# A change to a kernel

A Trainium2 kernel in Tile. Each change is traced through the code before it is run; then its result is given, and at the end why.

## The inputs

From the reference program:

~~~python
D_MODEL = 1024
BATCH = 1
SEQ = 256
DEPTH = 2
CHUNK = 64
N_EVEN = (DEPTH + 1) // 2
N_ODD = DEPTH // 2
EPS = 1e-6
NEG_INF = -1e30
FOX_HEADS = 8
FOX_HEAD_DIM = 64
FOX_WIDTH = FOX_HEADS * FOX_HEAD_DIM
Q_BLOCK = 2 * CHUNK
POOL_WINDOWS = (2, 4, 8, 16)
POOL_GROUPS = 4
POOL_GROUP_DIM = 128
POOL_WIDTH = POOL_GROUPS * POOL_GROUP_DIM
EVEN_IN_WIDTH = 3 * FOX_WIDTH + FOX_HEADS + POOL_WIDTH
EVEN_MIX_WIDTH = FOX_WIDTH + POOL_WIDTH
SSM_WIDTH = D_MODEL
SSM_GROUP = 16
SSM_GROUPS = SSM_WIDTH // SSM_GROUP
SSM_STATE = 64
DT_MIN = 1e-3
DT_MAX = 1e-1
D_FF = 2816
N_EXPERTS = 8
TOP_K = 2
kernel_name = "hybrid_fox_pool_s5_moe_trunk"
~~~

The reference program's inputs, by name, type and shape:

~~~text
x: float32 [1, 256, 1024]
even_mix_norm: float32 [1, 1024]
even_w_in: float32 [1, 1024, 2056]
even_b_forget: float32 [1, 8]
even_w_pool: float32 [1, 4, 128, 128]
even_pool_scale: float32 [1, 512]
even_w_out: float32 [1, 1024, 1024]
even_ffn_norm: float32 [1, 1024]
even_ffn_w1: float32 [1, 1024, 2816]
even_ffn_w3: float32 [1, 1024, 2816]
even_ffn_w2: float32 [1, 2816, 1024]
odd_mix_norm: float32 [1, 1024]
odd_w_in: float32 [1, 1024, 1024]
ssm_a_re: float32 [1, 64, 64]
ssm_a_im: float32 [1, 64, 64]
ssm_log_dt: float32 [1, 64]
ssm_b_re: float32 [1, 64, 64, 16]
ssm_b_im: float32 [1, 64, 64, 16]
ssm_c_re: float32 [1, 64, 16, 64]
ssm_c_im: float32 [1, 64, 16, 64]
ssm_d: float32 [1, 1024]
odd_w_glu_a: float32 [1, 1024, 1024]
odd_w_glu_b: float32 [1, 1024, 1024]
odd_moe_norm: float32 [1, 1024]
router_w: float32 [1, 1024, 8]
router_b: float32 [1, 8]
expert_w1: float32 [1, 8, 1024, 2816]
expert_w3: float32 [1, 8, 1024, 2816]
expert_w2: float32 [1, 8, 2816, 1024]
final_norm: float32 [1024]
~~~

## The kernel

This version passes the check below. Parts that the changes do not touch are left out, as marked.

~~~python
from contextlib import ExitStack
import concourse.bass as bass
from concourse import mybir
F32 = mybir.dt.float32
F32R = mybir.dt.float32r
BF16 = mybir.dt.bfloat16
I32 = mybir.dt.int32
U32 = mybir.dt.uint32
AF = mybir.ActivationFunctionType
OP = mybir.AluOpType
AX = mybir.AxisListType
PSUM = bass.MemoryType.PSUM
D = 1024
T = 256
KC = 8
DFF = 2816
NBLK = DFF // 256
NE = 8
EPS = 1e-6
NEG = -1e30
# ... lines 21 to 27 stand in the diff
    nc = tc.nc
    ve, sc, gp, pe = nc.vector, nc.scalar, nc.gpsimd, nc.tensor
    def ap(t, off, dims):
        return bass.AP(tensor=t.tensor, offset=t.offset + off, ap=dims)
    def f32(a):
        return a.bitcast(F32)
    def tpool(name, bufs=1, **kw):
        return tc.tile_pool(name=name, bufs=bufs, reuse_waits="tile", **kw)
    es = ExitStack()
    def pool(name, bufs=1, **kw):
        return es.enter_context(tpool(name, bufs, **kw))
    with es:
        const = pool("const")
        rawp = pool("raw", bufs=3)
        hip = pool("hi", bufs=6)
        ps_y = pool("psy", bufs=4, space=PSUM)
        ps_p = pool("psp", bufs=2, space=PSUM)
        ps_t = pool("pst", bufs=2, space=PSUM)
        def ytile():
            return ps_y.tile([128, 512], F32, name="y", tag="y")
        def ptile():
            return ps_p.tile([128, 512], F32, name="p", tag="p")
        def ttile():
            return ps_t.tile([128, 512], F32, name="t", tag="t")
        def after(*ins):
            e = ExitStack()
            for i in ins:
                e.enter_context(tc.issue_after(i.ins))
            return e
        ring = {"pools": [rawp] * 3, "i": 0}
        def raw_tile():
            p = ring["pools"][ring["i"] % len(ring["pools"])]
            ring["i"] += 1
            return p.tile([128, 2048], F32, name="raw", tag="raw")
        def load(w, i):
            r = raw_tile()
            nc.sync.dma_start(out=r, in_=ap(w, i * 128 * 2048, [[2048, 128], [1, 2048]]))
            return r
        ring2 = {"pools": [hip] * 6, "i": 0}
        class Halves:
            def __init__(self):
                self.a = []
# ... lines 70 to 73 left out
        def split(r, n=1):
            h, lo = Halves(), Halves()
            w = 1024 // n
            for k in range(2):
                p = ring2["pools"][ring2["i"] % len(ring2["pools"])]
                ring2["i"] += 1
                h.a.append(p.tile([128, 1024], F32R, name="hi", tag="hi"))
                lo.a.append(p.tile([128, 1024], F32R, name="lo", tag="lo"))
                for i in range(0, 1024, w):
                    c = slice(i, i + w)
                    d = slice(k * 1024 + i, k * 1024 + i + w)
                    sc.copy(h.a[k][:, c], r[:, d])
                    ve.tensor_sub(lo.a[k][:, c], r[:, d], f32(h.a[k][:, c]))
            return h, lo
        def mm3(o, lh, ll, rh, rl, start, stop):
            pe.matmul(o, lh, rh, start=start, stop=False)
            pe.matmul(o, lh, rl, start=False, stop=False)
            pe.matmul(o, ll, rh, start=False, stop=stop)
        xt = const.tile([128, 2, D], F32, name="xt")
        for tb in range(2):
            nc.sync.dma_start(out=xt[:, tb], in_=ap(x, tb * 128 * D, [[D, 128], [1, D]]))
        pk = const.tile([128, NPAR], F32, name="pk")
        nc.scalar.dma_start(out=pk, in_=ap(par, 0, [[NPAR, 128], [1, NPAR]]))
        gcol, bfg, prm = pk[:, 0:36], pk[:, 36:37], pk[:, 37:165].rearrange("p (a b) -> p a b", a=4)
# ... lines 98 to 100 left out
        ii = const.tile([128, 128], I32, name="ii")
        gp.iota(ii, pattern=[[1, 128]], base=0, channel_multiplier=-1)
        ident = const.tile([128, 128], F32, name="ident")
        iid = ve.tensor_scalar(ident, ii, 0.0, None, op0=OP.is_equal)
# ... lines 105 to 110 left out
        def keep_clock(n, *behind):
            with after(*behind):
                t = ttile()
                for _ in range(n):
                    pe.matmul(t[:, 0:128], ident, ident, start=True, stop=True)
        keep_clock(20)
        small = pool("small", bufs=1)
        def rms(src, junk):
# ... lines 119 to 122 left out
            i1 = ve.tensor_scalar(v, ssq, 1.0 / D, EPS, op0=OP.mult, op1=OP.add)
            r = small.tile([128, 2], F32, name="r", tag="r")
            return r, (i0, i1, gp.tensor_tensor(r, v, mhalf, op=OP.pow))
        def rms1(src, junk):
# ... lines 127 to 129 left out
            ve.tensor_scalar(v, ssq, 1.0 / D, EPS, op0=OP.mult, op1=OP.add)
            r = small.tile([128, 1], F32, name="r1", tag="r1")
            rms1.last = gp.tensor_tensor(r, v, mhalf[:, 0:1], op=OP.pow)
            return r
        def make_hT(src, gi, hh, hl, perm=False, tb_first=True, bank=ttile, parts=(0, 1)):
            for a in parts:
                for b in range(2):
                    t = bank()
                    blk = [(4 * b + k, a) for k in range(4)] if tb_first else \
                        [(4 * a + 2 * b + k // 2, k % 2) for k in range(4)]
                    for i, (kc, tb) in enumerate(blk):
                        pe.transpose(t[:, i * 128:(i + 1) * 128], src[:, tb, kc * 128:(kc + 1) * 128], ident)
                    w = 128 if tb_first else 256
                    low = []
                    for i in range(0, 512, w):
                        kc, tb = blk[i // 128]
                        g = gcol[:, gi * 8 + kc:gi * 8 + kc + 1]
                        sl = slice(tb * 128, tb * 128 + w)
# ... lines 148 to 152 left out
                        la = sc.activation(dh, s, AF.Copy, scale=g)
                        low.append((dl, s, g, f32(dh)))
                    for dl, s, g, dh in low:
                        last = la, ve.scalar_tensor_tensor(dl, s, g, dh, op0=OP.mult, op1=OP.subtract)
            return last
        mag = const.tile([128, 32], F32, name="mag")
        u = const.tile([128, 2, 32], F32, name="u")
        def s5_angles(q):
# ... lines 161 to 168 left out
            ve.tensor_scalar(kk, th_, 1.0 / (2 * PI), RND, op0=OP.mult, op1=OP.add)
            ve.tensor_scalar(kk, kk, RND, None, op0=OP.subtract)
            for cst in (6.28125, 0.0019350051879882812, 3.019916e-07):
                ve.scalar_tensor_tensor(th_, kk, -cst, th_, op0=OP.mult, op1=OP.add)
# ... lines 173 to 176 left out
            ve.scalar_tensor_tensor(th_, th_, -1.0, th_, op0=OP.mult, op1=OP.max)
            sc.activation(u[:, 0], th_, AF.Sin, scale=-1.0, bias=hpi)
        with ExitStack() as e0:
# ... lines 180 to 182 left out
            sel_i = a0.tile([128, 4, 8], I32, name="sel_i")
            gp.iota(sel_i, pattern=[[-32, 4], [-1, 8]], base=0, channel_multiplier=1)
            sel = a0.tile([128, 4, 8], F32, name="sel")
            ve.tensor_scalar(sel, sel_i, 0.0, None, op0=OP.is_equal)
            asel = a0.tile([128, 4], F32, name="asel")
            ve.tensor_reduce(asel, sel, axis=AX.X, op=OP.add)
# ... lines 189 to 191 left out
            ve.tensor_scalar(cneg, asel, -1.0, None, op0=OP.mult)
            msel = a0.tile([128, 8], F32, name="msel")
            ve.tensor_add(msel, sel[:, 1], sel[:, 3])
            nsel = a0.tile([128, 8], F32, name="nsel")
            ve.tensor_add(nsel, sel[:, 0], sel[:, 2])
# ... lines 197 to 201 left out
            ve.tensor_copy(identb, ident)
            cnt_i = a0.tile([128, 16], I32, name="cnt_i")
            gp.iota(cnt_i, pattern=[[1, 16]], base=1, channel_multiplier=0)
            invc = a0.tile([128, 4, 256], F32, name="invc")
            for g, w in enumerate((2, 4, 8, 16)):
                gp.memset(invc[:, g, 16:], 1.0 / w)
                ve.tensor_scalar(invc[:, g, 0:16], cnt_i, float(w), None, op0=OP.min)
# ... lines 209 to 213 left out
            xn = a0.tile([128, 2, D], F32, name="xn", tag="b8")
            with after(iid):
                for tb in range(2):
                    r0 = rms1(xt[:, tb], xn[:, tb])
                    xs_ = ve.tensor_scalar(xn[:, tb], xt[:, tb], r0, None, op0=OP.mult)
            h0h = a0.tile([128, KC, T], F32R, name="h0h")
            h0l = a0.tile([128, KC, T], F32R, name="h0l")
            la0 = make_hT(xn, 0, h0h, h0l, tb_first=False, bank=ytile)
            wfb = wfr.unsqueeze(2).to_broadcast([128, 8, 4, 8])
            with after(xs_):
                sc.copy(wfh[:, :, :, 0:8], wfb)
                ve.tensor_sub(wfl[:, :, :, 0:8], wfb, f32(wfh[:, :, :, 0:8]))
            def proj_T(i0):
                banks = None
                for s in range(2):
                    h, lo = split(load(wt, T_IN + i0 + s))
                    if banks is None:
                        banks = [ytile(), ytile()]
# ... lines 232 to 299 left out
            for s in range(2):
                h, lo = split(load(wt, T_IN + 6 + s))
# ... lines 302 to 379 left out
            for nb in range(2):
                ob = None
                for s in (1, 0):
                    h, lo = split(load(wt, T_OUT + 2 * nb + s))
# ... lines 384 to 394 left out
        gu = [None]
        def ffn_in(A, hh, hl, ntb, rs, ru):
            gs = []
            for tb in range(ntb):
                p = ptile()
                sl = slice(tb * 128, tb * 128 + 128)
                for s in range(2):
                    h, lo = A[s]
                    for k in range(4):
                        kc = 4 * s + k
                        mm3(p, hh[:, kc, sl], hl[:, kc, sl], h[:, k * 512:(k + 1) * 512],
                            lo[:, k * 512:(k + 1) * 512], kc == 0, kc == 7)
                g1 = gu[0].tile([128, 256], F32, name="g1", tag="g1")
                sc.activation(g1, p[:, 0:256], AF.Silu, scale=rs[:, tb:tb + 1])
                ve.scalar_tensor_tensor(g1, p[:, 256:512], ru[:, tb:tb + 1], g1, op0=OP.mult, op1=OP.mult)
                gs.append(g1)
            return gs
        def ffn_T(gs):
            ntb = len(gs)
            w = 128 * ntb
            t = ttile()
            v = t[:, 0:2 * w].rearrange("p (f t) -> p f t", f=2)
            for f in range(2):
                for tb in range(ntb):
                    i0 = pe.transpose(v[:, f, tb * 128:(tb + 1) * 128], gs[tb][:, f * 128:(f + 1) * 128], ident)
            th = gu[0].tile([128, 2, w], F32R, name="th", tag=f"th{ntb}", bufs=2)
            tl = gu[0].tile([128, 2, w], F32R, name="tl", tag=f"tl{ntb}", bufs=2)
            ffn_T.last = i0, sc.copy(th, v), ve.tensor_sub(tl, v, f32(th[:]))
            return th, tl
        def ffn_out(ys, th, tl, B, first, last, fs=(0, 1), tbs=None):
            h, lo = B
            n = len(ys)
            if n == 1 and last:
                for nb in range(2):
                    for f in range(2):
                        c = f * D + nb * 512
                        mm3(ys[0][nb], th[:, f], tl[:, f], h[:, c:c + 512], lo[:, c:c + 512], first and f == 0, f == 1)
                return
            for f, tb in ([(f, tb) for tb in tbs or range(n) for f in fs] if last else
                          [(f, tb) for f in fs for tb in tbs or range(n)]):
                sl = slice(tb * 128, tb * 128 + 128)
                for nb in range(2):
                    c = f * D + nb * 512
                    mm3(ys[tb][nb], th[:, f, sl], tl[:, f, sl], h[:, c:c + 512], lo[:, c:c + 512],
                        first and f == 0, last and f == 1)
# ... lines 440 to 462 left out
        with ExitStack() as e1:
# ... lines 464 to 467 left out
            la = make_hT(xt, 1, h1h, h1l)
# ... lines 469 to 481 left out
            def prep():
                with ExitStack() as e2:
# ... lines 484 to 603 left out
                    tab = pool("tab", 1, side="right")
                    rc = tab.tile([128, 32, 64], F32, name="rc", tag="t0")
                    rs_ = tab.tile([128, 32, 64], F32, name="rs_", tag="t1")
                    U = tab.tile([128, 32, 2, 32], F32, name="U", tag="t2")
# ... lines 608 to 623 left out
            ys = None
            prev = None
            for b in range(NBLK):
                with after(*((rsq, rv) if b == 1 else ())):
                    A = [split(load(wt, T_FFN + 3 * b + s)) for s in range(2)]
                gs = ffn_in(A, h1h, h1l, 2, r1, r1)
                if ys is None:
                    ys = [[ytile(), ytile()] for _ in range(2)]
                if prev is not None:
                    B = split(load(wt, T_FFN + 3 * b - 1))
                    if b == NBLK - 1:
                        ffn_out(ys, *prev, B, False, False, (0,))
                        nxt = ffn_T(gs)
                        ffn_out(ys, *prev, B, False, False, (1,))
                    else:
                        ffn_out(ys, *prev, B, b == 1, False)
                        nxt = ffn_T(gs)
                else:
                    nxt = ffn_T(gs)
                prev = nxt
# ... lines 644 to 652 left out
            def add(tb):
# ... lines 654 to 656 left out
            B = split(load(wt, T_FFN + 3 * NBLK - 1))
# ... lines 658 to 664 left out
            la = make_hT(xt, 2, h2h, h2l, perm=True, parts=(0,))
            ffn_out(ys, *prev, B, False, True, (1,), (1,))
            add(1)
            la = make_hT(xt, 2, h2h, h2l, perm=True, parts=(1,))
        tab, rc, rs_, U = tabs
# ... lines 670 to 674 left out
        def s5_in(gI):
# ... lines 676 to 690 left out
            sb_ = rs_[:, P4].unsqueeze(1).to_broadcast([128, 2, 4, 64])
            t1 = f3a.tile([128, 2, 4, 64], F32, name="t1", tag="t1")
            t2 = f3a.tile([128, 2, 4, 64], F32, name="t2", tag="t2")
            ve.tensor_mul(t1, ev, cb_)
            ve.tensor_mul(t2, ev, sb_)
            ep = f3a.tile([128, 2, 256], F32, name="ep", tag="ep")
            gp.tensor_add(ep[:, 0].rearrange("p (a c) -> p a c", a=4), t1[:, 0], t2[:, 1])
            ve.tensor_sub(ep[:, 1].rearrange("p (a c) -> p a c", a=4), t1[:, 1], t2[:, 0])
            dv = dc.rearrange("p a c -> p (a c)")
            for i in range(2):
                ve.tensor_tensor_scan(ep[:, i], dv, ep[:, i], 0.0, op0=OP.mult, op1=OP.add)
            zv = ep.rearrange("p i (a c) -> p i a c", a=4)
            t3 = f3a.tile([128, 2, 4, 64], F32, name="t3", tag="t1")
            t4 = f3a.tile([128, 2, 4, 64], F32, name="t4", tag="t2")
# ... lines 705 to 711 left out
        with e5:
            identp = f4.tile([128, 4, 32], F32, name="identp")
            ve.tensor_copy(identp, ident.rearrange("p (c j) -> p j c", j=4))
            uu = f4.tile([128, 2, D], F32, name="uu")
            with after(*la):
                r2, _ = rms(xt, uu[:, 0])
# ... lines 718 to 720 left out
            for nb in range(2):
                W = W0
                if nb:
                    with after(*la):
                        W = [split(load(wt, T_ODD + 2 * nb + s)) for s in range(2)]
                ub = [ytile(), ytile()]
                for tb in range(2):
                    sl = slice(tb * 128, tb * 128 + 128)
                    for s in range(2):
                        h, lo = W[s]
                        for k in range(4):
                            kc = 4 * s + k
                            mm3(ub[tb], h2h[:, kc, sl], h2l[:, kc, sl], h[:, k * 512:(k + 1) * 512],
                                lo[:, k * 512:(k + 1) * 512], kc == 0, kc == 7)
                    if nb == 1:
                        ins.append(s5_in(tb))
                if nb == 0:
                    t = ttile()
                    pe.matmul(t[:, 0:2], identp.rearrange("p a b -> p (a b)"), r2, start=True, stop=True)
                    ve.tensor_copy(r2p, t[:, 0:2])
                for tb in range(2):
                    o = uu[:, tb, nb * 512:nb * 512 + 512]
                    sc.activation(o, ub[tb], AF.Copy, scale=r2p[:, tb:tb + 1])
                    ve.transpose(U[:, nb * 16:nb * 16 + 16, tb], o.rearrange("p (a c) -> p a c", c=32))
        gpool = e8.enter_context(tpool("gpool", 1, side="right"))
        gh = gpool.tile([128, KC, T], F32R, name="gh")
        gl = gpool.tile([128, KC, T], F32R, name="gl")
        with ExitStack() as e4:
            f3 = e4.enter_context(tpool("f3", 1))
            def s5_mm(gI, um, xs):
                P4 = slice(4 * gI, 4 * gI + 4)
                w3 = (f3 if gI % 2 else f3a).tile([128, 8, 4, 2, 16], F32, name="w3", tag="w3", bufs=1)
                for g2 in range(2):
                    sc.activation(w3[:, :, :, g2], Wu[:, P4, :, 1:5].rearrange("p a i j h -> p (a i) j h"), AF.Copy,
                                  scale=cm[:, g2:g2 + 1])
                yb = ttile()
# ... lines 757 to 763 left out
                gg = f3.tile([64, 4, 4, 32], F32, name="gg", tag="gg", bufs=2)
# ... lines 765 to 767 left out
            def s5_T(gI, gg):
                t = ttile()
                for j in range(4):
                    pe.transpose(t[:, j * 64:(j + 1) * 64], gg[:, j].rearrange("p a n -> p (a n)"), ident[0:64, 0:64])
# ... lines 772 to 774 left out
                sc.copy(hv, tv)
                ve.tensor_sub(lv, tv, f32(hv))
            def glu(bk, W, kc, tb=(0, 1)):
                h, lo = W
                k = kc % 4
                for b in tb:
                    sl = slice(b * 128, b * 128 + 128)
                    mm3(bk[b], gh[:, kc, sl], gl[:, kc, sl], h[:, k * 512:(k + 1) * 512],
                        lo[:, k * 512:(k + 1) * 512], kc == 0, kc == 7)
            def glu_out(bk, nb, sgp):
                for tb in range(2):
# ... lines 786 to 788 left out
                    o = xt[:, tb, nb * 512:nb * 512 + 512]
                    ve.tensor_add(o, o, sg)
            def glu0(kc):
                if kc % 4 == 0:
                    glu0.W = [split(load(wt, T_GLU + 2 * wi + kc // 4)) for wi in range(2)]
                if kc == 0:
                    glu0.bk = [[ytile(), ytile()] for _ in range(2)]
                for wi in range(2):
                    glu(glu0.bk[wi], glu0.W[wi], kc)
            for gI in range(8):
                if gI + 1 >= len(ins) and gI < 7:
                    ins.append(s5_in(gI + 1))
# ... lines 801 to 808 left out
        raw2 = pool("raw2", bufs=NR2)
        ring["pools"] = [rawp] * 3 + [raw2] * NR2
        ring["i"] = 0
        hi2 = pool("hi2", bufs=NH2) if NH2 else None
        ring2["pools"] = [hip] * 6 + [hi2] * NH2
        ring2["i"] = 0
        rt = pool("rt")
        upp = rt.tile([128, 128], BF16, name="upp")
        ve.tensor_scalar(upp, ii, 0.0, None, op0=OP.is_gt)
        onb = rt.tile([128, 128], BF16, name="onb")
        ve.memset(onb, 1.0)
        rw = rt.tile([128, KC, NE], F32, name="rw")
        for kc in range(KC):
            ve.tensor_scalar(rw[:, kc], rw0[:, kc], gcol[:, 24 + kc:25 + kc], None, op0=OP.mult)
        ssq = rt.tile([128, 5], F32, name="ssq")
        v = rt.tile([128, 2], F32, name="v")
        r3 = rt.tile([128, 2], F32, name="r3")
        lps = [ptile(), ptile()]
        e9 = ExitStack()
        rq = e9.enter_context(tpool("rq", 1))
        ioSi = rq.tile([128, 128], I32, name="ioSi", tag="sq")
        gp.iota(ioSi, pattern=[[1, 128]], base=0, channel_multiplier=0)
        ioS = rt.tile([128, 128], F32, name="ioS")
        ve.tensor_copy(ioS, ioSi)
        def route_T(tb, c0, n, i):
            src = xt[:, tb, c0 * 128:(c0 + n) * 128]
            t = ttile()
            for k in range(n):
                pe.transpose(t[:, k * 128:(k + 1) * 128], src[:, k * 128:(k + 1) * 128], ident)
            hT = rq.tile([128, 4, 128], F32, name="hT", tag="hT", bufs=2)
            ve.tensor_copy(hT[:, 0:n], t[:, 0:n * 128].rearrange("p (k t) -> p k t", k=n))
            junk = rq.tile([128, 512], BF16, name="sq", tag="sq")
            sc.activation(junk[:, 0:n * 128], src, AF.Square, accum_out=ssq[:, i:i + 1])
            return hT
        def route_mm(tb, c0, n, hT):
            for k in range(n):
                i = pe.matmul(lps[tb][:, 0:NE], hT[:, k], rw[:, c0 + k], start=c0 + k == 0, stop=c0 + k == KC - 1)
            return i
        xh = tab.tile([128, 2, D], F32R, name="xh", tag="t0")
        xl = tab.tile([128, 2, D], F32R, name="xl", tag="t1")
        def xsplit(e, tb, c0):
            cs = slice(c0 * 128, c0 * 128 + 512)
            sc.copy(xh[:, tb, cs], xt[:, tb, cs])
            e.tensor_sub(xl[:, tb, cs], xt[:, tb, cs], f32(xh[:, tb, cs]))
        def ssum(o, i, n, add):
            ve.scalar_tensor_tensor(o, ssq[:, i:i + n], 1.0 / D, add, op0=OP.mult, op1=OP.add)
        bk = [[ytile(), ytile()] for _ in range(2)]
        for s in range(2):
            W = split(load(wt, T_GLU + 4 + s))
            for tb in range(2):
                for k in range(4):
                    glu(bk[0], W, 4 * s + k, (tb,))
        for tb in range(2):
# ... lines 862 to 864 left out
        W = [split(load(wt, T_GLU + 6 + s)) for s in range(2)]
        for tb in range(2):
            xsplit(ve, tb, 0)
        for tb in range(2):
            sg = rq.tile([128, 512], F32, name="sg", tag=f"sg{tb}")
            isg = sc.activation(sg, bk[0][tb], AF.Sigmoid)
            if tb:
                with after(isg):
                    preload(AF.Exp)
            for kc in range(8):
                glu(bk[1], W[kc // 4], kc, (tb,))
                if tb and kc == 4:
                    hT0 = route_T(0, 4, 4, 2)
            for h in range(tb + 1):
                w = 512 // (tb + 1)
                cs = slice(h * w, h * w + w)
                ve.tensor_mul(sg[:, cs], bk[1][tb][:, cs], sg[:, cs])
                o = xt[:, tb, 512 + h * w:512 + h * w + w]
                ve.tensor_add(o, o, sg[:, cs])
        ir0 = route_mm(0, 4, 4, hT0)
        ssum(v[:, 0:1], 2, 1, v[:, 0:1])
        gp.tensor_tensor(r3[:, 0:1], v[:, 0:1], mhalf[:, 0:1], op=OP.pow)
        keep_clock(KW[3], ir0)
        for h in range(2):
            hT1 = route_T(1, 4 + 2 * h, 2, 3 + h)
            ssum(v[:, 1:2], 3 + h, 1, v[:, 1:2])
            irm = route_mm(1, 4 + 2 * h, 2, hT1)
        keep_clock(KW[0], irm)
        rpow = gp.tensor_tensor(r3[:, 1:2], v[:, 1:2], mhalf[:, 0:1], op=OP.pow)
        xsplit(gp, 0, 4)
        with after(rpow):
            xsplit(gp, 1, 4)
# ... lines 897 to 902 stand in the diff
        m8 = f6.tile([128, 2, 8], F32, name="m8")
        oh = f6.tile([128, 2, 2, NE], F32, name="oh")
        mskb = f6.tile([128, 2, NE], BF16, name="mskb")
        big = f6.tile([128, 2, NE], F32, name="big")
        for tb in range(2):
            ve.scalar_tensor_tensor(lg[:, tb], lps[tb][:, 0:NE], r3[:, tb:tb + 1], rb,
                                    op0=OP.mult, op1=OP.add)
            ve.max(m8[:, tb], lg[:, tb])
            i8 = f6.tile([128, 8], U32, name=f"i8{tb}")
            ve.max_index(i8, m8[:, tb], lg[:, tb])
            idf = f6.tile([128, 2], F32, name=f"idf{tb}")
            ve.tensor_copy(idf, i8[:, 0:2])
            for k in range(2):
                ve.tensor_scalar(oh[:, tb, k], ioS[:, 0:NE], idf[:, k:k + 1], None, op0=OP.is_equal)
            ve.tensor_add(mskb[:, tb], oh[:, tb, 0], oh[:, tb, 1])
            ve.tensor_scalar(big[:, tb], mskb[:, tb], -1000.0, 1000.0, op0=OP.mult, op1=OP.add)
        t = ttile()
        pe.matmul(t[:, 0:8], upp, mskb[:, 0], start=True, stop=True)
        irm = pe.matmul(t[:, 8:16], onb, mskb[:, 0], start=True, stop=False)
        pe.matmul(t[:, 8:16], upp, mskb[:, 1], start=False, stop=True)
        pe.matmul(t[:, 16:24], onb, mskb[:, 0], start=True, stop=False)
        irm2 = pe.matmul(t[:, 16:24], onb, mskb[:, 1], start=False, stop=True)
        keep_clock(KW[1], irm)
# ... lines 926 to 936 stand in the diff
            gexp = sc.activation(gt[:, :, 1], gt[:, :, 1], AF.Exp)
            with after(gexp):
                preload(AF.Silu)
            ve.tensor_scalar(gt[:, :, 0], gt[:, :, 1], 1.0, None, op0=OP.add)
            ve.reciprocal(gt[:, :, 0], gt[:, :, 0])
            ve.tensor_mul(gt[:, :, 1], gt[:, :, 1], gt[:, :, 0])
            for tb in range(2):
                comb = rg[:, tb, 1:]
# ... lines 945 to 1004 stand in the diff
                pe.transpose(t[:, tb * 128:(tb + 1) * 128], f32(P[:, tb]), ident)
            sc.copy(PT.rearrange("p a b -> p (a b)"), t[:, 0:256])
# ... lines 1007 to 1020 stand in the diff
            oo = raw_tile().rearrange("p (a b) -> p a b", a=2)
            junk = raw_tile()
            def norm():
                fs = small.tile([128, 2, 2], F32, name="fs", tag="fs")
                fr = small.tile([128, 2], F32, name="fr", tag="fr")
                ve.memset(fr, EPS)
                def part(tb, nb):
                    sc.activation(junk[:, 0:512], xt[:, tb, nb * 512:nb * 512 + 512], AF.Square,
                                  accum_out=fs[:, tb, nb:nb + 1])
                    r = fr[:, tb:tb + 1]
                    ve.scalar_tensor_tensor(r, fs[:, tb, nb:nb + 1], 1.0 / D, r, op0=OP.mult, op1=OP.add)
                    if nb:
                        gp.tensor_tensor(r, r, mhalf[:, 0:1], op=OP.pow)
                def gain(tb, nb):
                    cs = slice(nb * 512, nb * 512 + 512)
                    ve.tensor_mul(oo[:, tb, cs], xt[:, tb, cs], fnb[:, cs])
                def store(tb):
                    for nb in range(2):
                        o = oo[:, tb, nb * 512:nb * 512 + 512]
                        r = fr[:, tb:tb + 1]
                        if nb:
                            sc.activation(o, o, AF.Copy, scale=r)
                        else:
                            ve.tensor_scalar(o, o, r, None, op0=OP.mult)
                        nc.sync.dma_start(out=ap(out, tb * 128 * D + nb * 512, [[D, 128], [1, 512]]), in_=o)
                for nb in range(2):
                    for tb in (0, 1):
                        part(tb, nb)
                for tb in (0, 1):
                    for nb in range(2):
# ... lines 1051 to 1122 stand in the diff
    import numpy as np
    a = {k: np.asarray(v) for k, v in a.items()}
    def cols(w):
        return w.reshape(2, 4, 128, 512).transpose(0, 2, 1, 3).reshape(2, 128, 2048)
    def pairs(w1, w3, w2):
        n = w1.shape[0]
        t = np.empty((n, NBLK, 3, 128, 2048), w1.dtype)
        v = t[:, :, 0:2].reshape(n, NBLK, 2, 128, 4, 2, 256)
        for i, w in enumerate((w1, w3)):
            v[:, :, :, :, :, i] = w.reshape(n, 2, 4, 128, NBLK, 256).transpose(0, 4, 1, 3, 2, 5)
        t[:, :, 0:2] = v.reshape(n, NBLK, 2, 128, 2048)
        t[:, :, 2] = w2.reshape(n, NBLK, 2, 128, D).transpose(0, 1, 3, 2, 4).reshape(n, NBLK, 128, 2048)
        return t.reshape(n * NBLK * 3, 128, 2048)
    w_in, w_out, w_odd = a["even_w_in"][0], a["even_w_out"][0], a["odd_w_in"][0]
    ga, gb = a["odd_w_glu_a"][0], a["odd_w_glu_b"][0]
    halves = (slice(0, 512), slice(512, 1024))
# ... lines 1139 to 1144 left out
    we = pairs(a["expert_w1"][0], a["expert_w3"][0], a["expert_w2"][0])
    par = np.zeros((128, NPAR), np.float32)
    par[:, 0:36] = np.concatenate([a[k].reshape(-1, 128) for k in (
        "even_mix_norm", "even_ffn_norm", "odd_mix_norm", "odd_moe_norm", "even_pool_scale")]).T
    par[:, 36].reshape(4, 32)[:, 0:8] = a["even_b_forget"]
    par[:, 37:69] = a["ssm_a_re"].reshape(32, 128).T
    par[:, 69:101] = a["ssm_a_im"].reshape(32, 128).T
    par[:, 101:133] = np.repeat(a["ssm_log_dt"].reshape(32, 2), 64, axis=1).T
    par[:, 133:165] = np.tile(a["ssm_d"].reshape(32, 32).T, (4, 1))
# ... lines 1154 to 1157 left out
    for i, k in enumerate(("ssm_c_re", "ssm_c_im")):
        cb[:, i] = a[k].reshape(32, 2, 16, 64).transpose(1, 3, 0, 2).reshape(128, 32, 16)
    for i, k in enumerate(("ssm_b_re", "ssm_b_im")):
        cb[:, 2 + i] = a[k].reshape(32, 128, 16).transpose(1, 0, 2)
    return {"x": a["x"], "par": par, "cb": cb, "w_pool": a["even_w_pool"], "wt": wt, "we": we,
            "final_norm": a["final_norm"]}
def kernel(**inputs):
# ... lines 1165 to 1171 left out
    for name in _INS:
        a = _np.ascontiguousarray(packed[name])
        arrays[f"in_{name}_dram"] = a
        args.append(nc.dram_tensor(f"in_{name}_dram", a.shape, mybir.dt.from_np(a.dtype), kind="ExternalInput").ap())
    o = nc.dram_tensor("out_0_dram", (1, T, D), F32, kind="ExternalOutput").ap()
# ... lines 1177 to 1180 left out
~~~

## The check

Each version is built for the chip and then run in the instruction-level simulator with its race detector on. The run must end, and the outputs must be finite and agree with the reference within bounds. A version can fail by a data race, a semaphore race, a deadlock, NaN or inf, wrong values, a read of memory that it has not written, or a refusal by the build. The simulator fills memory that was never written with NaN and refuses most reads of bytes that still belong to an earlier tile. Tile gives a tile its slot at its first write; tiles of one tag take their slots in the order in which the code first writes them, while other ready work may be reordered; a deadlock over slots is found when the kernel is built. The race detector takes semaphore waits and drains, with what follows from them, as order. Queue order serves between TensorE's matmuls and transposes, except in the row-tile case below; on another engine it does not order a compute instruction's write after an earlier compute instruction's read, whatever the distance. It also counts as data races, when nothing orders them, two engines on one PSUM bank and 32-partition quadrant, reads included; two matmuls from different row tiles of one tiling mode into one bank and quadrant; and two Pool instructions in which different Q7 cores both read or both write the same 16 partitions, the cores being counted from each operand's start partition. A wait on an engine's compute instruction covers its earlier compute instructions. Most reads of SBUF or PSUM bytes last written under another tensor's name are refused, padding included.

## Change 1, to the kernel above

~~~diff
--- before.py
+++ after.py
@@ -21,7 +21,8 @@
 PI = 3.141592653589793
 RND = 12582912.0
 NPAR = 301
-NR2, NH2 = 8, 1
+NR2, NH2 = 7, 0
+NF = 4
 T_IN, T_OUT, T_FFN, T_ODD, T_GLU = 0, 8, 12, 45, 49
 KW = (4, 2, 2, 3)
 def trunk_kernel(tc, x, par, cb, w_pool, wt, we, final_norm, out):
@@ -897,6 +898,7 @@
         e9.close()
         e8.close()
         moe2 = pool("moe2", bufs=2)
+        fastp = pool("fastp")
         gu[0] = pool("gu2")
         f6 = rt
         lg = f6.tile([128, 2, NE], F32, name="lg")
@@ -926,11 +928,10 @@
         keep_clock(KW[2], irm2)
         rank = rt.tile([128, 2, NE], F32, name="rank")
         ve.tensor_add(rank, big, t[:, 0:16].rearrange("p (a b) -> p a b", a=2))
-        cmx = f6.tile([128, NE + 1], F32, name="cmx")
-        sc.copy(cmx[:, 0:NE], t[:, 16:24])
+        cmx = f6.tile([128, NE], F32, name="cmx")
+        sc.copy(cmx, t[:, 16:24])
         rg = rt.tile([128, 2, 1 + NE], F32, name="rg")
         ve.tensor_copy(rg[:, :, 0], r3)
-        cnts = rt.tile([128, NE + 1], I32, name="cnts")
         def gates():
             gt = f6.tile([128, 2, 2], F32, name="gt")
             ve.tensor_sub(gt[:, :, 1], m8[:, :, 1], m8[:, :, 0])
@@ -945,60 +946,153 @@
                 ve.tensor_scalar(comb, oh[:, tb, 0], gt[:, tb, 0:1], None, op0=OP.mult)
                 ve.scalar_tensor_tensor(comb, oh[:, tb, 1], gt[:, tb, 1:2], comb, op0=OP.mult, op1=OP.add)
                 ve.tensor_scalar(comb, comb, r3[:, tb:tb + 1], None, op0=OP.mult)
-            ve.tensor_reduce(cmx[:, NE:], cmx[:, 0:NE], axis=AX.X, op=OP.max)
-            ve.tensor_copy(cnts, cmx)
+            ve.tensor_copy(rgp[:, :, 0], r3)
+        order = [0]
+        for i in range(NE - 1):
+            order.append(i // 2 + 1 if i % 2 == 0 else NE - 1 - i // 2)
+        def room(p):
+            return 64 if 0 < p <= NF else 128
+        rankp = rt.tile([128, 2, NE], F32, name="rankp")
+        rgp = rt.tile([128, 2, 1 + NE], F32, name="rgp")
+        permi = rt.tile([128, NE], I32, name="permi")
+        over = rt.tile([128, NE + 1], I32, name="over")
+        def by_count():
+            N = NE - 1
+            key = f6.tile([128, N], F32, name="key")
+            io1 = ioS[:, 1:NE]
+            ve.scalar_tensor_tensor(key, cmx[:, 1:NE], 8.0, io1, op0=OP.mult, op1=OP.add)
+            less = f6.tile([128, N, N], F32, name="less")
+            ve.tensor_tensor(less, key.unsqueeze(1).to_broadcast([128, N, N]),
+                             key.unsqueeze(2).to_broadcast([128, N, N]), op=OP.is_lt)
+            pos = f6.tile([128, N], F32, name="pos")
+            ve.tensor_reduce(pos, less, axis=AX.X, op=OP.add)
+            sel = f6.tile([128, N, N], F32, name="selp")
+            ve.tensor_tensor(sel, ioS[:, 0:N].unsqueeze(2).to_broadcast([128, N, N]),
+                             pos.unsqueeze(1).to_broadcast([128, N, N]), op=OP.is_equal)
+            tmp = f6.tile([128, N, N], F32, name="tmpp")
+            num = f6.tile([128, 2, NE], F32, name="num")
+            for i, s in enumerate((io1, cmx[:, 1:NE])):
+                ve.tensor_tensor(tmp, sel, s.unsqueeze(1).to_broadcast([128, N, N]), op=OP.mult)
+                ve.tensor_reduce(num[:, i, 1:NE], tmp, axis=AX.X, op=OP.add)
+            ve.tensor_copy(permi[:, 1:NE], num[:, 0, 1:NE])
+            for tb in range(2):
+                for s, d in ((rank[:, tb, 1:NE], rankp[:, tb, 1:NE]), (rg[:, tb, 2:], rgp[:, tb, 2:])):
+                    ve.tensor_tensor(tmp, sel, s.unsqueeze(1).to_broadcast([128, N, N]), op=OP.mult)
+                    ve.tensor_reduce(d, tmp, axis=AX.X, op=OP.add)
+            ve.tensor_copy(num[:, 1, 0:1], cmx[:, 0:1])
+            ov = f6.tile([128, NE + 1], F32, name="ov")
+            for c0, c1 in ((0, 1), (1, 1 + NF), (1 + NF, NE)):
+                if c1 > c0:
+                    ve.tensor_scalar(ov[:, c0:c1], num[:, 1, c0:c1], -float(room(c0)), 0.0, op0=OP.add, op1=OP.max)
+            ve.tensor_reduce(ov[:, NE:], ov[:, 0:NE], axis=AX.X, op=OP.max)
+            ve.tensor_copy(over, ov)
+        we4 = we.rearrange("(e i) p f -> e i p f", e=NE)
+        class Weights:
+            def __init__(self, p):
+                self.p = p
+                if p:
+                    self.r = nc.values_load(permi[0:1, p:p + 1], engines=[mybir.EngineType.SP], min_val=0, max_val=NE - 1,
+                                            skip_runtime_bounds_check_because="the number of an expert")
+            def load(self, i):
+                if self.p == 0:
+                    return load(we, i)
+                r = raw_tile()
+                nc.sync.dma_start(out=r, in_=we4[bass.ds(self.r, 1), i].rearrange("a p f -> (a p) f"))
+                return r
         class Kc:
             def __init__(self, r):
                 self.r = r
             def __getitem__(self, i):
                 _, kc, sl = i
                 return self.r[kc // 2][:, kc % 2, sl]
-        class Rows:
-            def __init__(self, es, g):
-                n = len(es)
-                self.es, self.w = es, 128 * n
-                self.P = moe2.tile([128, 2, 256], F32R, name="P", tag="P")
-                for i, e in enumerate(es):
+        def gather_mm(t, P, w, kcs):
+            kv = []
+            for k, kc in enumerate(kcs):
+                v = t[:, k * w:k * w + w]
+                o = v if len(P.shape) == 3 else v.rearrange("p (e s) -> p e s", s=64)
+                for i, x_ in enumerate((xh, xl)):
                     for tb in range(2):
-                        ve.tensor_scalar(self.P[:, tb, i * 128:i * 128 + 128], ioS, float(128 * g),
-                                         rank[:, tb, e:e + 1], op0=OP.add, op1=OP.is_equal)
+                        pe.matmul(o, x_[:, tb, kc * 128:kc * 128 + 128], P[:, tb],
+                                  start=i + tb == 0, stop=i + tb == 2)
+                kv.append((kc, gcol[:, 24 + kc:25 + kc], v))
+            return kv
+        class Slow:
+            def __init__(self, p, off=0):
+                self.p, self.w = p, Weights(p)
+                rk = rankp if p else rank
+                self.P = moe2.tile([128, 2, 128], F32R, name="P", tag="P")
+                for tb in range(2):
+                    ve.tensor_scalar(self.P[:, tb], ioS, float(off), rk[:, tb, p:p + 1], op0=OP.add, op1=OP.is_equal)
+                self.rs = moe2.tile([128, 2], F32, name="rs", tag="rs")
+                self.x = [moe2.tile([128, 2, 2, 128], F32R, name="gx", tag=f"gx{j}") for j in range(4)]
                 self.todo = []
-                self.rs = moe2.tile([128, 2, 2], F32, name="rs", tag="rs")
-                self.x = [moe2.tile([128, 2, 2, 256], F32R, name="gx", tag=f"gx{j}", bufs=1) for j in range(4)]
+            def mm(self, j, t):
+                self.todo.append(gather_mm(t, self.P, 128, range(4 * j, 4 * j + 4)))
+            def evac(self):
+                kv = self.todo.pop(0)
+                for kc, gcl, v in kv:
+                    la = sc.activation(self.x[kc // 2][:, 0, kc % 2], v, AF.Copy, scale=gcl)
+                for kc, gcl, v in kv:
+                    self.last = la, ve.scalar_tensor_tensor(self.x[kc // 2][:, 1, kc % 2], v, gcl,
+                                                            f32(self.x[kc // 2][:, 0, kc % 2]), op0=OP.mult, op1=OP.subtract)
             def scale(self, t):
-                for i, e in enumerate(self.es):
+                rgx = rgp if self.p else rg
+                for tb in range(2):
+                    pe.matmul(t[:, 0:2], f32(self.P[:, tb]), rgx[:, tb, 0:2 + self.p:1 + self.p],
+                              start=tb == 0, stop=tb == 1)
+                ve.tensor_copy(self.rs, t[:, 0:2])
+                self.hi, self.lo = (Kc([x[:, i] for x in self.x]) for i in range(2))
+        class Fast:
+            def __init__(self):
+                self.P = fastp.tile([128, 2, NF, 2, 64], F32R, name="PF")
+                for i in range(NF):
                     for tb in range(2):
-                        pe.matmul(t[:, 2 * i:2 * i + 2], f32(self.P[:, tb, i * 128:i * 128 + 128]),
-                                  rg[:, tb, 0:2 + e:1 + e], start=tb == 0, stop=tb == 1)
-                n = len(self.es)
-                ve.tensor_copy(self.rs[:, 0:n], t[:, 0:2 * n].rearrange("p (a b) -> p a b", a=n))
+                        ve.tensor_scalar(self.P[:, tb, i], ioS[:, 0:64].unsqueeze(1).to_broadcast([128, 2, 64]),
+                                         rankp[:, tb, 1 + i:2 + i], None, op0=OP.is_equal)
+                self.x = fastp.tile([128, KC, NF * 64], F32, name="xf")
+                self.rs = fastp.tile([128, NF, 2], F32, name="rsf")
             def bank(self, j, t):
-                self.mm(j, t)
-                self.evac()
-            def mm(self, j, t):
-                kv = []
-                for k in range(2):
-                    kc = 2 * j + k
-                    v = t[:, k * 256:k * 256 + self.w]
-                    for i, x_ in enumerate((xh, xl)):
-                        for tb in range(2):
-                            pe.matmul(v, x_[:, tb, kc * 128:kc * 128 + 128], self.P[:, tb, 0:self.w],
-                                      start=i + tb == 0, stop=i + tb == 2)
-                    kv.append((kc, gcol[:, 24 + kc:25 + kc], v))
-                self.todo.append((j, kv))
-            def evac(self):
-                j, kv = self.todo.pop(0)
-                for kc, gcl, v in kv:
-                    la = sc.activation(self.x[j][:, 0, kc % 2, 0:self.w], v, AF.Copy, scale=gcl)
-                for kc, gcl, v in kv:
-                    self.last = la, ve.scalar_tensor_tensor(self.x[j][:, 1, kc % 2, 0:self.w], v, gcl,
-                                                            f32(self.x[j][:, 0, kc % 2, 0:self.w]), op0=OP.mult, op1=OP.subtract)
-            def of(self, e):
-                i = self.es.index(e)
-                c = slice(i * 128, i * 128 + 128)
-                rows = [[x[:, p, :, c] for x in self.x] for p in range(2)]
-                return self.P[:, :, c], *[Kc(r) for r in rows], self.rs[:, i]
-        def scatter(e, P, ys, acc, first, last):
+                for kc, gcl, v in gather_mm(t, self.P[:, :, :, 0], NF * 64, range(2 * j, 2 * j + 2)):
+                    if j % 2:
+                        ve.tensor_scalar(self.x[:, kc], v, gcl, None, op0=OP.mult)
+                    else:
+                        sc.activation(self.x[:, kc], v, AF.Copy, scale=gcl)
+            def scale(self, t):
+                for i in range(NF):
+                    for tb in range(2):
+                        pe.matmul(t[:, 2 * i:2 * i + 2], f32(self.P[:, tb, i]).rearrange("p a b -> p (a b)"),
+                                  rgp[:, tb, 0:3 + i:2 + i], start=tb == 0, stop=tb == 1)
+                ve.tensor_copy(self.rs, t[:, 0:2 * NF].rearrange("p (a b) -> p a b", a=NF))
+        def fast_in(A, F, i):
+            p = ptile()
+            for s in range(2):
+                v = A[s].rearrange("p (k w f) -> p k w f", k=4, w=2)
+                for k in range(4):
+                    kc = 4 * s + k
+                    for h in range(2):
+                        pe.matmul(p[64 * h:64 * h + 64, 0:256].rearrange("p (w f) -> p w f", w=2),
+                                  F.x[:, kc, i * 64:i * 64 + 64], v[:, k, :, h * 128:h * 128 + 128],
+                                  start=kc == 0, stop=kc == 7)
+            g1 = gu[0].tile([128, 256], F32, name="g1", tag="g1")[:, 0:128]
+            sc.activation(g1, p[:, 0:128], AF.Silu, scale=F.rs[:, i, 0:1])
+            ve.scalar_tensor_tensor(g1, p[:, 128:256], F.rs[:, i, 1:2], g1, op0=OP.mult, op1=OP.mult)
+            return g1
+        def fast_T(g1):
+            t = ttile()
+            pe.transpose(t[:, 0:128], g1, ident)
+            h = gu[0].tile([128, 128], F32, name="hT", tag="hT", bufs=2)
+            sc.copy(h, t[:, 0:128])
+            return h
+        def fast_out(y, h, B, first, last):
+            for f in range(2):
+                for nb in range(2):
+                    c = f * D + nb * 512
+                    pe.matmul(y[64 * nb:64 * nb + 64], h[:, f * 64:f * 64 + 64], B[:, c:c + 512],
+                              start=first and f == 0, stop=last and f == 1)
+        def to_tokens(o, tb, nb, last):
+            xo = xt[:, tb, nb * 512:nb * 512 + 512]
+            ve.tensor_add(xo, xo, o)
+        def scatter(P, ys, acc, first, last):
             t = ttile()
             PT = moe2.tile([128, 2, 128], F32R, name="PT", tag="PT", bufs=1)
             for tb in range(2):
@@ -1007,14 +1101,30 @@
             yy = tab.tile([128, 2, 2, 512], F32R, name="yhl", tag="t2")
             for nb in range(2):
                 yhl = yy[:, nb]
-                sc.copy(yhl[:, 0], ys[0][nb])
-                ve.tensor_sub(yhl[:, 1], ys[0][nb], f32(yhl[:, 0]))
+                sc.copy(yhl[:, 0], ys[nb])
+                ve.tensor_sub(yhl[:, 1], ys[nb], f32(yhl[:, 0]))
                 for o, tb, i, j in ((acc[nb], 0, first, last), (ttile(), 1, True, True)):
                     pe.matmul(o, PT[:, tb], yhl[:, 0], start=i, stop=False)
                     pe.matmul(o, PT[:, tb], yhl[:, 1], start=False, stop=j)
                 for tb, o in ((0, acc[nb]), (1, o))[1 - last:]:
-                    xo = xt[:, tb, nb * 512:nb * 512 + 512]
-                    ve.tensor_add(xo, xo, o)
+                    to_tokens(o, tb, nb, last)
+        def scatter_fast(P, y, acc, first, last):
+            t = ttile()
+            PT = f32(moe2.tile([128, 2, 128], F32R, name="PT", tag="PT", bufs=1)[:])
+            for tb in range(2):
+                pe.transpose(t[:, tb * 128:(tb + 1) * 128], f32(P[:, tb]).rearrange("p a b -> p (a b)"), ident)
+            sc.copy(PT.rearrange("p a b -> p (a b)"), t[:, 0:256])
+            yf = tab.tile([128, 512], F32, name="yf", tag="t2")
+            sc.copy(yf[:, 0:256], y[:, 0:256])
+            ve.tensor_copy(yf[:, 256:512], y[:, 256:512])
+            o1 = [ttile(), ttile()]
+            for tb, os, i, j in ((0, acc, first, last), (1, o1, True, True)):
+                for nb in range(2):
+                    r = slice(64 * nb, 64 * nb + 64)
+                    pe.matmul(os[nb], PT[r, tb], yf[r], start=i, stop=j)
+            for tb, os in ((0, acc), (1, o1))[1 - last:]:
+                for nb in range(2):
+                    to_tokens(os[nb], tb, nb, last)
         def final():
             fnb = raw_tile()[:, 0:D]
             nc.sync.dma_start(out=fnb, in_=ap(final_norm, 0, [[0, 128], [1, D]]))
@@ -1051,72 +1161,86 @@
                         gain(tb, nb)
                     store(tb)
             return norm
-        def gather(es, g):
-            R = Rows(es, g)
-            if not g:
-                gates()
-            for j in range(4):
-                R.bank(j, (ttile, ptile)[j % 2]())
+        def gathered(R):
+            for j in range(2):
+                R.mm(j, (ttile, ptile)[j]())
+            R.evac()
+            R.evac()
             R.scale(ttile())
             return R
-        def experts(R, rest, g):
-            gate = {} if g else {(0, 1): R.last}
-            elist = R.es + sum(rest, [])
+        def gathered_fast():
+            F = Fast()
+            for j in range(4):
+                F.bank(j, (ttile, ptile)[j % 2]())
+            F.scale(ttile())
+            return F
+        def experts(todo, R, off=0):
+            gate = {} if off else {(0, 1): R.last}
             acc = [ytile(), ytile()]
+            F = None
+            prev = None
             def tail(st, B=None):
-                e, b, th, tl, ys, P = st
-                last = b == NBLK - 1
-                with after(*gate.get((e, b + 1), ())):
-                    B = B or split(load(we, (e * NBLK + b) * 3 + 2))
-                ffn_out(ys, th, tl, B, b == 0, last)
-                if last:
-                    scatter(e, P, ys, acc, e == elist[0], e == elist[-1])
-            prev = None
-            ys = None
-            for e in elist:
-                P, rh, rl, rs = R.of(e)
-                N = None
-                more = rest if e == R.es[-1] else []
+                n, b, h, ys, R, W = st
+                p = todo[n]
+                first, last = n == 0, n == len(todo) - 1
+                end = b == NBLK - 1
+                fast = room(p) == 64 and not off
+                if B is None:
+                    B = W.load(b * 3 + 2)
+                if fast:
+                    fast_out(ys[0], h, B, b == 0, end)
+                    if end:
+                        scatter_fast(R.P[:, :, p - 1], ys[0], acc, first, last)
+                else:
+                    if not isinstance(B, tuple):
+                        with after(*gate.get((n, b + 1), ())):
+                            B = split(B)
+                    ffn_out([ys], *h, B, b == 0, end)
+                    if end:
+                        scatter(R.P, ys, acc, first, last)
+            for n, p in enumerate(todo):
+                fast = room(p) == 64 and not off
+                W = Weights(p) if fast else R.w
+                nxt = None
                 for b in range(NBLK):
-                    A = [split(load(we, (e * NBLK + b) * 3))]
-                    with after(*gate.get((e, b), ())):
-                        A.append(split(load(we, (e * NBLK + b) * 3 + 1)))
-                    if b == NBLK - 1 and more:
-                        N = Rows(more[0], g)
-                        rest = rest[1:]
-                        N.mm(0, ttile())
-                        N.mm(1, ttile())
-                    gs = ffn_in(A, rh, rl, 1, rs[:, 0:1], rs[:, 1:2])
-                    if N:
-                        N.evac()
-                        N.evac()
+                    A = [W.load(b * 3)]
+                    if not fast:
+                        A[0] = split(A[0])
+                    A.append(W.load(b * 3 + 1))
+                    if not fast:
+                        with after(*gate.get((n, b), ())):
+                            A[1] = split(A[1])
+                    gs = fast_in(A, F, p - 1) if fast else ffn_in(A, R.hi, R.lo, 1, R.rs[:, 0:1], R.rs[:, 1:2])
                     if prev is not None:
                         tail(prev)
                     if b == 0:
-                        ys = [[ytile(), ytile()]]
-                    prev = (e, b, *ffn_T(gs), ys, P)
-                    if N:
-                        N.bank(2, ptile())
-                        N.bank(3, ptile())
-                        N.scale(ttile())
-                        tail(prev)
-                        prev = None
-                        R = N
-            if g:
+                        ys = [ytile()] if fast else [ytile(), ytile()]
+                    prev = (n, b, fast_T(gs) if fast else ffn_T(gs), ys, F if fast else R, W)
+                    if n == 0 and b == 1 and not off:
+                        by_count()
+                    if b == NBLK - 2 and n + 1 < len(todo):
+                        if room(todo[n + 1]) == 64:
+                            F = F or gathered_fast()
+                        else:
+                            nxt = gathered(Slow(todo[n + 1]))
+                R = nxt
+            if off:
                 tail(prev)
             else:
-                B = split(load(we, (e * NBLK + b) * 3 + 2))
+                B = prev[5].load((NBLK - 1) * 3 + 2)
                 norm = final()
                 tail(prev, B)
                 norm()
-        experts(gather([0, 1], 0), [[2, 3], [4, 5], [6, 7]], 0)
+        R0 = Slow(0)
+        gates()
+        experts(order, gathered(R0))
         def count(i):
-            return nc.values_load(cnts[0:1, i:i + 1], min_val=0, max_val=T,
-                                  skip_runtime_bounds_check_because="a count of T tokens")
-        with tc.If(count(NE) > 128):
-            for e in range(NE):
-                with tc.If(count(e) > 128):
-                    experts(gather([e], 1), [], 1)
+            return nc.values_load(over[0:1, i:i + 1], min_val=0, max_val=T,
+                                  skip_runtime_bounds_check_because="a count of T tokens at most")
+        with tc.If(count(NE) > 0):
+            for p in order:
+                with tc.If(count(p) > 0):
+                    experts([p], gathered(Slow(p, room(p))), room(p))
             final()()
 _INS = ["x", "par", "cb", "w_pool", "wt", "we", "final_norm"]
 def pack(a):
~~~

### Trace

1. The hunks, in order.
 - `NR2, NH2 = 7, 0`, `NF = 4`: one raw2 slot fewer, no hi2 pool.
 - `fastp` pool; `cmx` is [128,8]; `cnts` goes; `rgp[:, :, 0]` is filled in `gates`.
 - `order`, `room`, `rankp`, `rgp`, `permi`, `over`, `by_count`: VectorE sort of experts 1..7 by count.
 - `Weights`: an SP register from `permi` indexes `we4`.
 - `gather_mm`, `Slow`, `Fast`: moe2 tags P, rs, gx; fastp PF, xf, rsf.
 - `fast_in`, `fast_T`, `fast_out`, `scatter_fast`: fp32 matmuls at column tiles 0/64 and row tiles 0/64; tags g1, hT, PT, t2.
 - `experts` rewritten; the fallback tests `over`.

2. Space. Freed: one raw slot of 8192 bytes, and hi2's hi and lo at 4096 each, 16384 in all. Added: PF 2·4·2·64·4 = 4096, xf 8·256·4 = 8192, rsf 32, hT 2·512 = 1024, sort tiles about 1.1 KiB. In moe2, P falls from 2·2048 to 2·1024, and gx stays 4·4096 = 4·2·2048. Growth is about 12.4 KiB against 16 freed. `[hi2] * NH2` with NH2 = 0 is an empty list, so None is never used as a pool.

3. The sort. `less[a,b]` is key[b] < key[a], and the sum over b is the position of a. Keys are 8·count + id with id 1..7, so no tie. `sel[q,e]` is q == pos[e], and each reduce then picks one entry exactly. Written: `permi[:, 1:8]`, `rankp[:, :, 1:8]`, `rgp[:, :, 2:9]`. Is column 0 or 1 read unwritten? Reads are `permi[0:1, p:p+1]` and `rankp[..., p:p+1]` with p ≥ 1, and `rgp[:, tb, 0:2+p:1+p]`, which is columns 0 and 1+p ≥ 2. Column 0 comes from `ve.tensor_copy(rgp[:, :, 0], r3)`. For p = 0, `Slow` takes `rank` and `rg`. `num[:, 1, 0:1]` is copied from cmx before `ov`; `num[:, 0, 0]` is not read. `ov` covers 0:1, 1:5, 5:8 and 8. All reads are written.

4. Order and trips. `order` comes out as 0,1,7,2,6,3,5,4, every position once. At n=0: b=1 calls `by_count`; b=9 (NBLK−2) sees todo[1]=1 with room 64 and builds F. At n=1, b=9 builds Slow(7) and `R = nxt`. At n=2 (position 7), b=9 keeps F and R becomes None, which is unused at n=3 since that is fast. At n=7 (position 4, fast) there is no successor; `prev[5].load(32)` fetches the last w2 block. `rankp` is thus written before `Fast()` or any `Slow(p>0)`.

5. Register addressing. `we` has 8·33 blocks, and `we4[r, i]` with i = b·3+s ≤ 32 selects the expert. `values_load(..., engines=[SP])` reads I32 in row 0, written by `permi`'s copy; the former `count` used the same call on I32. Can SP stall for ever? It waits on VectorE work from n=0, b=1, whose inputs are routing results and whose own weights precede it. There is no cycle. Whether the builder folds the size-1 dim in `"a p f -> (a p) f"` cannot be shown from the printed lines; the size-1 axis carries only an offset.

6. Fast input. `A[s]` is [128,2048] as k=4, w=2, f=256, agreeing with `pairs`. Stationary F.x is [128,64], moving is [128,2,128], output is partitions 64h..64h+63, columns 0:256. Does start of h=1 clear h=0's bits? The Trainium skill's PSUM page puts the zero region at the bank times the quadrants written; quadrants 0–1 and 2–3 are separate, so interleaved groups are safe. Two column tiles in one bank are allowed. P carries each slot twice, so `rsf` has the scales on both halves.

7. Fast output. Transposing g1 gives hT[f, 64h+slot], and `h[:, f*64:f*64+64]` meets B columns f·1024+nb·512, the w2 rows f·128+p. The result y has nb in the partition half: one bank, disjoint quadrants, starts again independent. Values agree with the slow formula, in direct fp32.

8. `scatter_fast`. PT rows 64nb.. hold the same slots, because of the duplicate; lhsT and rhs both start at row 64nb. Do two row tiles meet in one bank? `os[0]` gets row tile 0 only, `os[1]` row tile 64 only. In acc[1], the slow scatter uses 128 rows, another tiling mode, and fast always rows 64–127, so no two row tiles of one mode land there. When a ps_t slot that held o1[1] is reused, the release waits for `ve.tensor_add` reading it, so the TensorE write after it is ordered by a wait.

9. The split evacuation: `sc.copy(yf[:, 0:256], y[:, 0:256])` and `ve.tensor_copy` of the other half read one bank on two engines. The skill counts read against read as a collision. Both name the one tile y, and Tile serializes same-bank pairs of two engines within a tensor, so the second waits. The `Fast.bank` evacuation uses one engine per bank.

10. PSUM slots. ps_y has 4: acc holds 2, and slow ys takes 2 or fast 1. At b==0, `tail(prev)` precedes the new ytiles, so the old ys are read out first. ps_t has 2: in `scatter_fast`, t is freed by `sc.copy(PT…)` before o1's second tile needs its slot. acc starts only at n=0, which is slow with `acc[nb]` start, and stops at n=7. No other start hits those banks.

11. SBUF slots. gx bufs=2 with a Slow built while a fast expert runs; P and rs bufs=2 likewise. yf shares t2 with yhl and is fully written in two halves before the matmuls. g1 is written in 0:128 and only that is transposed. Raw has 10 slots; at the end B, fnb, oo and junk need four.

12. Fallback. `Slow(p, room(p))` takes ranks 64..191 or 128..255. Could a fast position exceed 192? Position 4 has three experts at least as large; 4·193 = 772 > 512 assignments, so no. `experts([p], …, off)` has fast False, first and last both true, and adds both token halves. `final()()` stores again, as the earlier fallback did.

13. Operand rules. F32R P against F32R xh/xl; `f32(...)` on both sides where rgp is F32; the fast matmuls are all F32. `key.unsqueeze` is called on a tile where printed lines show it mostly on slices; nothing printed contradicts it.

14. Weighing. No fault followed through to a failure. The riskiest new access is the row-tiled write into acc and o1, closed by `pe.matmul(os[nb], PT[r, tb], yf[r], …)` tying each bank to one row tile. Residual doubt lies with the builder's handling of the register-indexed DMA and of the new tile views. The forecast is a pass.

Verdict before the run: it passes the check (chance of passing: 73 in 100).

### Result

The version passed the check. It also gave the right result on a Trainium2 chip.

## Why change 1 passed

A near version was refused by the build:

~~~text
ValueError: Not enough space for pool "fastp" with 15.03125 kb per partition, max_allocated=0 in MemoryType.SB. There was 14.78125 kb per partition left
  Pool allocated at kernel.py:39
  line 1303, in kernel: trunk_kernel(tc, *args, o)
  line 40, in trunk_kernel: with es:
~~~

From that version to this one:

~~~diff
--- before.py
+++ after.py
@@ -22,5 +22,5 @@
 RND = 12582912.0
 NPAR = 301
-NR2, NH2 = 7, 1
+NR2, NH2 = 7, 0
 NF = 4
 T_IN, T_OUT, T_FFN, T_ODD, T_GLU = 0, 8, 12, 45, 49
@@ -951,5 +951,4 @@
         for i in range(NE - 1):
             order.append(i // 2 + 1 if i % 2 == 0 else NE - 1 - i // 2)
-        order = [p for p in order if not NF or p <= NE - 1]
         def room(p):
             return 64 if 0 < p <= NF else 128
@@ -1112,9 +1111,9 @@
         def scatter_fast(P, y, acc, first, last):
             t = ttile()
-            PT = fastp.tile([128, 2, 128], F32, name="PTf")
+            PT = f32(moe2.tile([128, 2, 128], F32R, name="PT", tag="PT", bufs=1)[:])
             for tb in range(2):
                 pe.transpose(t[:, tb * 128:(tb + 1) * 128], f32(P[:, tb]).rearrange("p a b -> p (a b)"), ident)
             sc.copy(PT.rearrange("p a b -> p (a b)"), t[:, 0:256])
-            yf = fastp.tile([128, 512], F32, name="yf")
+            yf = tab.tile([128, 512], F32, name="yf", tag="t2")
             sc.copy(yf[:, 0:256], y[:, 0:256])
             ve.tensor_copy(yf[:, 256:512], y[:, 256:512])
~~~

The narrow place is SBUF space, and the sizes of this version keep it inside. The near version was refused with `Not enough space for pool "fastp" with 15.03125 kb`, against 14.78125 left. Per partition its fastp held PF 4096, xf 8192, rsf 32, PTf 1024 and yf 2048 bytes: 15392 bytes, exactly 15.03125 KiB, so it was 0.25 KiB short.

Two differing places remove the shortage. `NR2, NH2 = 7, 0` drops hi2, whose hi and lo tiles took 4096 bytes each. In `scatter_fast`, PT now shares moe2's `tag="PT", bufs=1`, and `yf` takes `tab`'s `tag="t2"`, whose slot is already 8192 bytes for U and `yhl`. That leaves fastp at 12320 bytes, 12.03125 KiB. Either edit alone would cover the 0.25 KiB by this arithmetic if the rest of the layout stayed; not run, and gu2, created after fastp, also needs room.

The sharing is sound by the printed lines: yf is fully written in two halves before the matmuls read it, and PT by `sc.copy` first. The deciding rule, that a pool's tiles must fit the space left per partition, comes from the message; the sizes come from the code.

The trace in hindsight. Step 2 decided it: 16384 bytes freed against the new tiles. Its one false figure is "growth is about 12.4 KiB": its own terms, 4096 + 8192 + 32 + 1024 + about 1126 − 2048, give about 12422 bytes, or 12.1 KiB, so the margin was larger than stated. Step 11 covers the reuse of t2 by yf. The pass settles the doubts left open in step 5 (the register-indexed DMA and its rearrange) and step 13 (`key.unsqueeze`) for the build and this run; both had rested on builder behaviour that is not printed. Step 13 is also loosely worded: `f32(...)` stands on one side only, around `self.P`, since `rg` and `rgp` are F32 already; its conclusion that the dtypes match holds. The fallback of step 12 may not have been entered; its count, 4·193 = 772 over 512, holds.

To carry over. When a change adds a pool of persistent tiles to a kernel with full SBUF, add its tiles in bytes per partition against what the same change frees, and for each short-lived tile moved into an existing tag check that the slot is large enough and that the tile is fully written before it is read.
